# A change to a kernel

A Trainium2 kernel in Tile for eight cores. Each change is traced through the code before it is run; then its result is given, and at the end why.

## The inputs

From the reference program:

~~~python
D_MODEL = 1024
BATCH = 1
SEQ = 256
DEPTH = 1
N_Q_HEADS = 8
N_KV_HEADS = 4
GQA_GROUP = N_Q_HEADS // N_KV_HEADS
HEAD_DIM = 128
WINDOW = 128
BLOCK = 128
N_HALO = -(-WINDOW // BLOCK)
NEG_INF = -1e30
CONV_CH = D_MODEL
CONV_WIDTH = 31
CONV_PAD = (CONV_WIDTH - 1) // 2
CONV_IN_W = 2 * CONV_CH
Q_W = N_Q_HEADS * HEAD_DIM
KV_W = N_KV_HEADS * HEAD_DIM
GATE_W = 2 * D_MODEL
Q_OFF = CONV_IN_W
K_OFF = Q_OFF + Q_W
V_OFF = K_OFF + KV_W
G_OFF = V_OFF + KV_W
IN_WIDTH = G_OFF + GATE_W
N_GROUPS = 4
EXPERTS_PER_GROUP = 8
N_EXPERTS = N_GROUPS * EXPERTS_PER_GROUP
TOP_K = 2
EXPERT_HIDDEN = D_MODEL // 4
LN_EPS = 1e-5
DEEPNORM_ALPHA = (2.0 * DEPTH) ** 0.25
DEEPNORM_BETA = (8.0 * DEPTH) ** -0.25
kernel_name = "hybrid_conv_swa_hmoe_encoder"
_drawn_inputs = setup_float32
def setup_float32(seed: int = 0) -> dict:
    key = jax.random.key(0)
    ks = jax.random.split(key, 24)
    L, D = DEPTH, D_MODEL
    f32 = jnp.float32
    def nrm(k, shape, scale):
        return jax.random.normal(k, shape, f32) * scale
    x = nrm(ks[0], (BATCH, SEQ, D), 1.0)
    w_in = nrm(ks[1], (L, D, IN_WIDTH), D ** -0.5)
    w_in = w_in.at[:, :, V_OFF:V_OFF + KV_W].multiply(DEEPNORM_BETA)
    return {
        "x": x,
        "w_in": w_in,
        "b_gate": nrm(ks[2], (L, GATE_W), 0.02),
        "w_dw": nrm(ks[3], (L, CONV_WIDTH, CONV_CH), CONV_WIDTH ** -0.5),
        "b_dw": nrm(ks[4], (L, CONV_CH), 0.02),
        "conv_ln_g": 1.0 + nrm(ks[5], (L, CONV_CH), 0.02),
        "conv_ln_b": nrm(ks[6], (L, CONV_CH), 0.02),
        "w_conv_proj": nrm(ks[7], (L, CONV_CH, D), CONV_CH ** -0.5),
        "attn_sink": nrm(ks[8], (L, N_Q_HEADS), 0.5),
        "w_attn_proj": nrm(ks[9], (L, Q_W, D), Q_W ** -0.5),
        "w_out": nrm(ks[10], (L, D, D), D ** -0.5 * DEEPNORM_BETA),
        "ln1_g": 1.0 + nrm(ks[11], (L, D), 0.02),
        "ln1_b": nrm(ks[12], (L, D), 0.02),
        "w_router_group": nrm(ks[13], (L, D, N_GROUPS), D ** -0.5),
        "b_router_group": nrm(ks[14], (L, N_GROUPS), 0.01),
        "w_router_expert": nrm(ks[15], (L, D, N_EXPERTS), D ** -0.5),
        "b_router_expert": nrm(ks[16], (L, N_EXPERTS), 0.01),
        "w_gate_up": nrm(ks[17], (L, N_EXPERTS, D, 2 * EXPERT_HIDDEN), D ** -0.5),
        "w_down": nrm(ks[18], (L, N_EXPERTS, EXPERT_HIDDEN, D), EXPERT_HIDDEN ** -0.5 * DEEPNORM_BETA),
        "ln2_g": 1.0 + nrm(ks[19], (L, D), 0.02),
        "ln2_b": nrm(ks[20], (L, D), 0.02),
    }
def setup_float32(seed=0):
    import zlib
    import numpy as np
    out = dict(_drawn_inputs(seed))
    spreads = {}
    factors = {'b_gate': 8.0,
     'b_dw': 7.782,
     'conv_ln_g': 8.0,
     'conv_ln_b': 8.0,
     'attn_sink': 42.046,
     'b_router_group': 5.963,
     'b_router_expert': 17.347,
     'ln2_g': 8.122,
     'ln2_b': 8.38}
    for name, (base, spread) in spreads.items():
        noise = np.random.default_rng([zlib.crc32(name.encode()), seed]).standard_normal(out[name].shape)
        drawn = base * np.exp(spread * noise) if base else spread * noise
        out[name] = __import__('jax').numpy.asarray(drawn.astype(out[name].dtype))
    for name, factor in factors.items():
        out[name] = (out[name] * factor).astype(out[name].dtype)
    return out
def setup_inputs():
    return {k: jnp.asarray(v).astype(jnp.bfloat16) for k, v in setup_float32(0).items()}
~~~

## The kernel

This version passes the check below. Parts that the changes do not touch are left out, as marked.

~~~python
import numpy as np
import concourse.bass as bass
from concourse import mybir
BF = mybir.dt.bfloat16
HF = mybir.dt.float16
F32 = mybir.dt.float32
I32 = mybir.dt.int32
ACT = mybir.ActivationFunctionType
ALU = mybir.AluOpType
AX = mybir.AxisListType
ET = mybir.EngineType
ALL8 = ("core_a", "core_b", "hbm")
ALPHA = 2.0 ** 0.25
EPS = 1e-5
GROUPS = [list(range(8))]
CAP = 64
def input_shard_spec():
    return {
        "w_dw": (None, None, ALL8),
        "b_dw": (None, ALL8),
        "w_conv_proj": (None, None, ALL8),
        "w_attn_proj": (None, None, ALL8),
        "w_out": (None, ALL8, None),
        "attn_sink": (None, ALL8),
        "w_router_group": (None, ALL8, None),
        "w_router_expert": (None, ALL8, None),
    }
def kernel(tc, ins, outs):
    nc = tc.nc
    pid = nc.sync.partition_id()
    slopes = np.repeat((2.0 ** -np.arange(1, 9, dtype=np.float32))[:, None], 128, axis=1)
    slope_tab = nc.inline_tensor(np.ascontiguousarray(slopes.astype(np.float32)))
    w_in = ins["w_in"][0].rearrange("(k p) n -> p k n", p=128)
    def after(inst, dep):
        tc.add_manual_dep(
            inst.ins, dep.ins.name,
            mybir.DependencyInfo(mybir.DependencyClass.Sync, mybir.DependencyReason.DATA),
            reason="keep the DMA queues free for the exchange",
        )
    with (
        tc.tile_pool(name="sb", bufs=1) as sb,
        tc.tile_pool(name="wk", bufs=3) as wk,
        tc.tile_pool(name="ov", bufs=1) as ov,
        tc.tile_pool(name="ps", bufs=4, space=bass.MemoryType.PSUM) as ps,
        tc.tile_pool(name="psb", bufs=1, space=bass.MemoryType.PSUM) as psb,
    ):
        def S(shape, dt, name):
            return sb.tile(shape, dt, name=name)
        def G(shape, dt, name):
            return ps.tile(shape, dt, name=name, tag="g")
        def B4(i, shape, dt, name):
            return psb.tile(shape, dt, name=name, tag=f"b{i}")
# ... lines 53 to 57 left out
        x1t = [S([128, 8, 128], HF, f"x1t{b}") for b in range(2)]
        wr = S([128, 8, 36], BF, "wr")
        mk = S([128, 2, 4], BF, "mk")
        cw = S([128, 2, 4], F32, "cw")
        m_rx = [S([128, 2, 4, 128], HF, f"m_rx{i}") for i in range(2)]
        f_all = [S([128, 4, 128], BF, f"f_all{i}") for i in range(4)]
        shared = [h_rx, st_rx, s_all, o_all, *y_rx, *x1t, wr, mk, cw, *m_rx, *f_all]
        with (
            tc.collective(replica_groups=GROUPS, shared_outs=[t[:] for t in shared], sems=16) as cc,
            tc.manual_schedule(engines={ET.PE, ET.DVE, ET.Activation, ET.Pool, ET.SP}),
        ):
            (sem_h, sem_st, sem_s, sem_o, sem_y0, sem_y1, sem_x, sem_k, sem_c, sem_m0, sem_m1, sem_w, *sem_f) = cc.sems
            def bcast(dst, src, sem, **kw):
                n = cc.remote_dma_broadcast_einops(dst, src, remote_sem=sem, **kw)
                return n, cc.last_trigger
            x_sb = S([128, 2, 1024], BF, "x_sb")
            nc.sync.dma_start(out=x_sb[:, 0, :], in_=ins["x"][0, 0:128, :])
            nc.scalar.dma_start(out=x_sb[:, 1, :], in_=ins["x"][0, 128:256, :])
            V = S([16, 256], BF, "V")
            nc.vector.memset(V[:], 0.0)
            onesf = S([128, 512], BF, "onesf")
            nc.vector.memset(onesf[:], 1.0)
            nc.scalar.dma_start(
                out=V[:].rearrange("p (a c) -> p a c", c=64)[:, 0:4:3, :],
                in_=ins["w_dw"][0, 0:31:2, :].rearrange("p (a c) -> p a c", c=64))
            nc.scalar.dma_start(out=V[0:15, 64:192], in_=ins["w_dw"][0, 1:31:2, :])
            def wslice(off, name, parts=1, dep=None):
                t = S([128, 8, 128], BF, name)
                w = 8 // parts
                for i in range(parts):
                    d = nc.sync.dma_start(out=t[:, i * w:(i + 1) * w, :], in_=w_in[:, i * w:(i + 1) * w, bass.ds(off, 128)])
                    if dep is not None and i == 0:
                        after(d, dep)
                return t
            w_g = wslice(pid * 128 + 1024, "w_g", 2)
            w_a = wslice(pid * 128, "w_a", 2)
            bdr = S([1, 128], BF, "bdr")
            nc.sync.dma_start(out=bdr[:], in_=ins["b_dw"][:, :])
            kvo = (pid // 2) * 128
            w_q = wslice(pid * 128 + 2048, "w_q")
            slope = S([128, 1], F32, "slope")
            nc.sync.dma_start(out=slope[:], in_=slope_tab[bass.ds(pid, 1), :].rearrange("a p -> p a"))
            sink_b = S([128, 1], BF, "sink_b")
            nc.sync.dma_start(out=sink_b[:], in_=ins["attn_sink"][0].partition_broadcast(128))
            w_k = wslice(kvo + 3072, "w_k")
            gbc = S([8, 6, 128], BF, "gbc")
            gb = S([128, 6, 128], BF, "gb")
            def load_affine(i0, i1):
                for i in range(i0, i1):
                    nme = ["conv_ln_g", "conv_ln_b", "ln1_g", "ln1_b", "ln2_g", "ln2_b"][i]
                    nc.sync.dma_start(out=gbc[:, i, :], in_=ins[nme][0].rearrange("(j c) -> j c", c=128))
            load_affine(0, 2)
            w_v = wslice(kvo + 3584, "w_v")
            load_affine(2, 6)
            wrs = S([128, 36], BF, "wrs")
            nc.sync.dma_start(out=wrs[:, 0:4], in_=ins["w_router_group"][0])
            nc.sync.dma_start(out=wrs[:, 4:36], in_=ins["w_router_expert"][0])
            vecs = S([2, 128], BF, "vecs")
            nc.sync.dma_start(out=vecs[:], in_=ins["b_gate"][0].rearrange("(k c p) -> k c p", k=2, p=128)[:, bass.ds(pid, 1), :])
            dist = S([128, 2, 256], F32, "dist")
            nc.gpsimd.iota(dist[:], pattern=[[-128, 2], [1, 256]], base=0, channel_multiplier=-1, allow_small_or_imprecise_dtypes=True)
            ident = S([128, 128], BF, "ident")
            nc.gpsimd.affine_select(out=ident[:], in_=onesf[:, 0:128], pattern=[[1, 128]], compare_op=ALU.is_equal, fill=0.0, base=0, channel_multiplier=-1)
            qi = S([128, 128], I32, "qi")
            nc.gpsimd.iota(qi[:], pattern=[[1, 128]], base=128, channel_multiplier=-1)
            tri = S([128, 128], BF, "tri")
            nc.gpsimd.affine_select(out=tri[:], in_=onesf[:, 0:128], pattern=[[1, 128]], compare_op=ALU.is_gt, fill=0.0, base=0, channel_multiplier=-1)
            slot = S([128, 256 - CAP], F32, "slot")
            nc.gpsimd.iota(slot[:], pattern=[[1, 256 - CAP]], base=0, channel_multiplier=0, allow_small_or_imprecise_dtypes=True)
            sj0 = S([8, 128], BF, "sj0")
            nc.gpsimd.affine_select(out=sj0[:], in_=onesf[0:8, 0:128], pattern=[[1, 128]], compare_op=ALU.is_ge, fill=0.0, base=0, channel_multiplier=-16)
            sj = S([8, 128], BF, "sj")
            nc.gpsimd.affine_select(out=sj[:], in_=sj0[:], pattern=[[-1, 128]], compare_op=ALU.is_ge, fill=0.0, base=15, channel_multiplier=16)
            mhalf = S([128, 2], F32, "mhalf")
            nc.gpsimd.memset(mhalf[:], -0.5)
# ... lines 133 to 135 left out
            HP = S([128, 2, 288], HF, "HP")
            nc.vector.memset(HP[:], 0.0)
            nc.vector.scalar_tensor_tensor(out=dist[:], in0=dist[:], scalar=-1.0, in1=dist[:], op0=ALU.mult, op1=ALU.max)
            far = S([128, 2, 256], F32, "far")
# ... lines 140 to 143 left out
            for i in range(3):
                nc.tensor.matmul(warm[:], lhsT=onesf[:, 0:128], rhs=onesf[:], start=True, stop=True)
            PAD = 0
            for i in range(PAD):
                nc.tensor.matmul(warm[:, 0:4], lhsT=onesf[:, 0:128], rhs=onesf[:, 0:4], start=True, stop=True)
            xT = S([128, 8, 256], BF, "xT")
            tps = []
            for b in range(2):
# ... lines 152 to 154 left out
                for i in range(2):
# ... lines 156 to 158 left out
                    else:
                        nc.scalar.copy(o, tp[i][:])
            vps = G([128, 2, 16], BF, "vps")
            for h in range(2):
# ... lines 163 to 165 left out
            DG = [S([128, 16, 64], BF, f"DG{h}") for h in range(2)]
            def diag(eng, h, a, b):
                eng.tensor_tensor(
                    out=DG[h][:, a:b, :], in0=id2[:].unsqueeze(1).to_broadcast([128, b - a, 64]),
                    in1=vT[:, h, a:b].unsqueeze(2).to_broadcast([128, b - a, 64]), op=ALU.mult)
            diag(nc.vector, 0, 0, 16)
            diag(nc.gpsimd, 1, 8, 16)
            diag(nc.vector, 1, 0, 8)
            def proj(w, name):
                p = G([128, 256], F32, name)
                for k in range(8):
                    nc.tensor.matmul(p[:], lhsT=w[:, k, :], rhs=xT[:, k, :], start=(k == 0), stop=(k == 7))
                return p
            gp = proj(w_g, "gp")
            th = S([128, 256], F32, "th")
            nc.scalar.activation(th[:], gp[:], ACT.Tanh, scale=0.5)
            ap_ = proj(w_a, "ap")
            bdp = B4(2, [128, 128], F32, "bdp")
            nc.tensor.matmul(bdp[:], lhsT=onesf[0:1, 0:128], rhs=bdr[:], start=True, stop=True)
            for h in range(2):
                r = slice(64 * h, 64 * h + 64)
                nc.vector.scalar_tensor_tensor(out=HP[r, h, 15:271], in0=th[r, :], scalar=1.0, in1=ap_[r, :], op0=ALU.add, op1=ALU.mult)
                q = slice(64 - 64 * h, 128 - 64 * h)
                nc.vector.tensor_copy(HP[q, h, 14:270], HP[r, h, 15:271])
            cp = [B4(b, [128, 2, 64], F32, f"cp{b}") for b in range(2)]
            for h in range(2):
                for b in range(2):
                    for p in range(16):
                        nc.tensor.matmul(cp[b][:, h, :], lhsT=HP[:, h, bass.DynSlice(2 * p + b, 128, step=2)], rhs=DG[h][:, p, :],
                                         start=(h == 0 and p == 0), stop=(p == 15), skip_group_check=True)
            bdw = S([128, 128], BF, "bdw")
            nc.scalar.copy(bdw[:], bdp[:])
            nslope = S([128, 1], F32, "nslope")
            nc.vector.tensor_scalar(out=nslope[:], in0=slope[:], scalar1=-(128.0 ** 0.5), scalar2=None, op0=ALU.mult)
            bias = S([128, 2, 256], F32, "bias")
            nc.vector.scalar_tensor_tensor(out=bias[:], in0=dist[:], scalar=nslope[:, 0:1], in1=far[:], op0=ALU.mult, op1=ALU.add)
            sink = S([128, 1], F32, "sink")
            nc.vector.tensor_copy(sink[:], sink_b[:])
            identh = S([128, 128], HF, "identh")
            nc.gpsimd.tensor_copy(identh[:], ident[:])
            q1 = S([128, 128], I32, "q1")
            nc.vector.tensor_scalar(out=q1[:], in0=qi[:], scalar1=15, scalar2=None, op0=ALU.bitwise_and)
            Qm = S([128, 128], F32, "Qm")
            nc.vector.tensor_scalar(out=Qm[:], in0=q1[:], scalar1=0, scalar2=1.0 / 1024, op0=ALU.is_equal, op1=ALU.mult)
            h_tx = S([128, 2, 128], HF, "h_tx")
            st_tx = S([128, 4], F32, "st_tx")
            jk = S([128, 128], F32, "jk")
            for b in range(2):
                h_near = nc.vector.scalar_tensor_tensor(
                    out=h_tx[:, b, :], in0=cp[b][:].rearrange("p h c -> p (h c)"), scalar=1.0, in1=bdw[:],
                    op0=ALU.mult, op1=ALU.add, accum_out=st_tx[:, b:b + 1])
                nc.scalar.activation(jk[:], h_tx[:, b, :], ACT.Square, accum_out=st_tx[:, 2 + b:3 + b])
            n, h_sent = bcast(h_rx[:].rearrange("p b c -> p (b c)"), h_tx[:].rearrange("p b c -> p (b c)"), sem_h, rearrange="R (S q) f -> S (R q) f")
            cc.wait_inc(sem_h, n, acquire=[h_rx[:]])
            n, _ = bcast(st_rx[:], st_tx[:], sem_st, rearrange="R (S q) f -> S (R q) f")
            cc.wait_inc(sem_st, n, acquire=[st_rx[:]])
            n, _ = bcast(wr[:], wrs[:], sem_w, repeat="R p n -> S p R n")
            cc.wait_inc(sem_w, n, acquire=[wr[:]])
            def whole(n, name, pat, dep=None):
                t = S([128, 8, 128], BF, name)
                d = nc.sync.dma_start(out=t[:], in_=ins[n][0].rearrange(pat, k=8))
                if dep is not None:
                    after(d, dep)
                return t
            w_ga = wslice(pid * 128 + 5120, "w_ga", dep=h_near)
            w_gc = wslice(pid * 128 + 4096, "w_gc")
            wcp = whole("w_conv_proj", "wcp", "(k p) n -> p k n")
            wo = S([128, 1024], BF, "wo")
            nc.sync.dma_start(out=wo[:], in_=ins["w_out"][0])
            qp = proj(w_q, "qp")
            qT = S([128, 256], HF, "qT")
            nc.scalar.copy(qT[:], qp[:])
            def affine(i):
                gbp = B4(2 + i, [128, 3, 128], F32, f"gbp{i}")
                nc.tensor.matmul(gbp[:].rearrange("p i c -> p (i c)"), lhsT=sj[:], rhs=gbc[:, 3 * i:3 * i + 3, :].rearrange("p i c -> p (i c)"), start=True, stop=True)
                nc.scalar.copy(gb[:, 3 * i:3 * i + 3, :], gbp[:])
            affine(0)
            def ln_stats(stats, nm_, pool_pow=False):
                sp_ = G([128, 4], F32, nm_ + "sp")
                nc.tensor.matmul(sp_[:], lhsT=Qm[:], rhs=stats, start=True, stop=True)
                sv = S([128, 4], F32, nm_ + "sv")
                nc.vector.tensor_add(sv[:], sp_[:], eps4[:])
                mu = sv[:, 0:2]
                va = S([128, 2], F32, nm_ + "va")
                nc.vector.scalar_tensor_tensor(out=va[:], in0=mu, scalar=-1.0, in1=mu, op0=ALU.mult, op1=ALU.mult)
                rs = S([128, 2], F32, nm_ + "rs")
                if pool_pow:
                    vb = S([128, 2], F32, nm_ + "vb")
                    nc.vector.tensor_add(vb[:], va[:], sv[:, 2:4])
                    nc.gpsimd.tensor_tensor(out=rs[:], in0=vb[:], in1=mhalf[:], op=ALU.pow)
                else:
                    for b in range(2):
                        nc.scalar.activation(rs[:, b:b + 1], sv[:, 2 + b:3 + b], ACT.Sqrt, bias=va[:, b:b + 1])
                return mu, rs
            def ln_center(z, mu, gi, nm_, sd=None):
                zc = S([128, 2, 128], F32, nm_ + "zc")
                for b in range(2):
                    nc.vector.scalar_tensor_tensor(out=zc[:, b, :], in0=z[b], scalar=mu[:, b:b + 1], in1=gb[:, gi, :], op0=ALU.subtract, op1=ALU.mult)
                if sd is not None:
                    nc.vector.reciprocal(sd[:], sd[:])
                return zc
            def ln_out(zc, rs, gi, out_ap, b):
                return nc.vector.scalar_tensor_tensor(out=out_ap, in0=zc[:, b, :], scalar=rs[:, b:b + 1], in1=gb[:, gi + 1, :], op0=ALU.mult, op1=ALU.add)
            kp = G([128, 256], F32, "kp")
            for k in range(3):
                nc.tensor.matmul(kp[:], lhsT=w_k[:, k, :], rhs=xT[:, k, :], start=(k == 0), stop=False)
            mu, rs = ln_stats(st_rx[:], "cl", True)
            for k in range(3, 8):
                nc.tensor.matmul(kp[:], lhsT=w_k[:, k, :], rhs=xT[:, k, :], start=False, stop=(k == 7))
            kT = S([128, 256], HF, "kT")
            nc.scalar.copy(kT[:], kp[:])
            zc = ln_center([h_rx[:, b, :] for b in range(2)], mu, 0, "cl")
            sp = G([128, 2, 256], F32, "sp")
            for b in range(2):
                nc.tensor.matmul(sp[:, b, :], lhsT=qT[:, b * 128:(b + 1) * 128], rhs=kT[:], start=True, stop=True)
            vp = G([128, 2, 128], F32, "vp")
            for b in range(2):
# ... lines 283 to 291 left out
            dg = S([128, 2, 128], HF, "dg")
            def scores(b):
                nc.vector.tensor_tensor_reduce(out=sc[:, b, :], in0=sp[:, b, :], in1=bias[:, b, :], scale=128.0 ** -0.5, scalar=sink[:, 0:1], op0=ALU.add, op1=ALU.max, accum_out=mx[:, b:b + 1])
                nc.vector.tensor_scalar(out=nm[:, b:b + 1], in0=mx[:, b:b + 1], scalar1=-1.0, scalar2=None, op0=ALU.mult)
            ga = proj(w_ga, "ga")
            rd = [S([128, 1], F32, f"rd{b}") for b in range(2)]
            def probs(b):
                nc.scalar.activation(pe[:, b, :], sc[:, b, :], ACT.Exp, bias=nm[:, b:b + 1], accum_out=den[:, b:b + 1])
                nc.scalar.activation(es[:, b:b + 1], nm[:, b:b + 1], ACT.Exp, bias=sink[:, 0:1])
            def normalizer(b):
                nc.vector.tensor_add(rd[b][:], den[:, b:b + 1], es[:, b:b + 1])
                nc.vector.reciprocal(rd[b][:], rd[b][:])
                nc.vector.tensor_scalar(out=dg[:, b, :], in0=identh[:], scalar1=rd[b][:, 0:1], scalar2=None, op0=ALU.mult)
# ... lines 305 to 310 left out
                ln_out(zc, rs, 0, hn[:, b, :], b)
                nc.scalar.activation(ht[:, b, :], hn[:, b, :], ACT.Tanh, scale=0.5)
            scores(1)
            stp = G([128, 2, 128], HF, "stp")
            s_tx = S([128, 8, 16, 2], HF, "s_tx")
            for b in range(2):
                nc.vector.scalar_tensor_tensor(out=s2[:, b, :], in0=ht[:, b, :], scalar=1.0, in1=hn[:, b, :], op0=ALU.add, op1=ALU.mult)
                nc.tensor.transpose(stp[:, b, :], s2[:, b, :], identh[:])
            probs(1)
            normalizer(0)
            s_near = nc.vector.tensor_scalar(
                out=s_tx[:].rearrange("c j q b -> c b j q"), in0=stp[:].rearrange("c b (j q) -> c b j q", q=16),
                scalar1=0.5, scalar2=None, op0=ALU.mult)
            n, s_sent = bcast(s_all[:], s_tx[:].rearrange("c j q b -> c j (q b)"), sem_s, repeat="R p k t -> S p R k t")
            cc.wait_inc(sem_s, n, acquire=[s_all[:]])
            wap = whole("w_attn_proj", "wap", "(p k) n -> p k n", s_near)
            normalizer(1)
            nc.scalar.copy(v_sb[:], vp[:])
            tpp = [G([128, 256], F32, f"tpp{j}") for j in range(2)]
            gc = proj(w_gc, "gc")
            for b in range(2):
                for j in range(2):
                    nc.tensor.matmul(tpp[j][:, b * 128:(b + 1) * 128], lhsT=pe[:, b, j * 128:(j + 1) * 128], rhs=dg[:, b, :], start=(b == 0), stop=True, skip_group_check=True)
            pT = S([128, 2, 256], HF, "pT")
            nc.vector.tensor_copy(pT[:, 0, :], tpp[0][:])
            nc.scalar.copy(pT[:, 1, :], tpp[1][:])
            op_ = B4(3, [128, 256], F32, "op")
            for j in range(2):
                o_near = nc.tensor.matmul(op_[:], lhsT=v_sb[:, j, :], rhs=pT[:, j, :], start=(j == 0), stop=(j == 1))
            o_tx = S([128, 256], HF, "o_tx")
            nc.vector.tensor_copy(o_tx[:], op_[:])
            n, o_sent = bcast(o_all[:], o_tx[:], sem_o, repeat="R (a k) t -> S (R a) k t", sizes={"k": 8})
            cc.wait_inc(sem_o, n, acquire=[o_all[:]])
            xo = S([128, 2, 128], BF, "xo")
            xov = ins["x"][0].rearrange("(r q b) (j c) -> r j q b c", q=16, b=2, c=128)
            for b in range(2):
                d = nc.sync.dma_start(out=xo[:, b, :], in_=xov[bass.ds(pid, 1), :, :, b, :][0])
                if b == 0:
                    after(d, o_near)
            br = S([1, 36], BF, "br")
            nc.sync.dma_start(out=br[:, 0:4], in_=ins["b_router_group"][:, :])
            nc.sync.dma_start(out=br[:, 4:36], in_=ins["b_router_expert"][:, :])
            E = S([128, 8 * 144], BF, "E")
            nc.gpsimd.memset(E[:], 0.0)
            nc.gpsimd.tensor_scalar(
                out=E[:].rearrange("p (j r) -> p j r", r=144)[:, :, 0:16],
                in0=q1[:].rearrange("p (j r) -> p j r", r=16), scalar1=0, scalar2=None, op0=ALU.is_equal)
            xoa = S([128, 2, 128], HF, "xoa")
            nc.gpsimd.tensor_scalar(out=xoa[:], in0=xo[:], scalar1=ALPHA, scalar2=None, op0=ALU.mult)
            wgu_all = S([128, 4, 8, 512], BF, "wgu")
            wdn_all = S([128, 4, 2, 1024], BF, "wdn")
            wgu = [wgu_all[:, e] for e in range(4)]
            wdn = [wdn_all[:, e] for e in range(4)]
            pieces = []
            for e in range(4):
                src = ins["w_gate_up"][0].rearrange("e (k p) n -> e p k n", p=128)
                for i in range(4):
                    pieces.append((wgu[e][:, 2 * i:2 * i + 2, :], src, e, slice(2 * i, 2 * i + 2)))
                src = ins["w_down"][0].rearrange("e (k p) n -> e p k n", p=128)
                for i in range(2):
                    c = slice(512 * i, 512 * i + 512)
                    pieces.append((wdn[e][:, :, c], src[:, :, :, c], e, slice(0, 2)))
            def load_experts(k, dep=None):
                for i in range(k):
                    if not pieces:
                        return
                    dst, src, e, sl = pieces.pop(0)
                    d = nc.sync.dma_start(out=dst, in_=src[bass.ds(pid + 8 * e, 1)][0, :, sl, :])
                    if i == 0 and dep is not None:
                        after(d, dep)
            load_experts(4)
            def keep_warm(k, n=128):
                w = G([128, 512], F32, "kw")
                for i in range(k * 512 // n):
                    nc.tensor.matmul(w[:, 0:n], lhsT=onesf[:, 0:128], rhs=onesf[:, 0:n], start=True, stop=True)
            cop = G([128, 8, 32], F32, "cop")
            for k in range(8):
                nc.tensor.matmul(cop[:], lhsT=wcp[:, k, :], rhs=s_all[:, :, k, :], start=(k == 0), stop=(k == 7))
            tg = [S([128, 256], F32, f"tg{i}") for i in range(2)]
            gbT = G([128, 2], BF, "gbT")
            nc.tensor.transpose(gbT[:], vecs[:], ident[0:2, 0:2])
            gbias = S([128, 2], F32, "gbias")
            nc.scalar.activation(gbias[:], gbT[:], ACT.Copy, scale=0.5)
            nc.scalar.activation(tg[1][:], ga[:], ACT.Tanh, scale=0.5, bias=gbias[:, 1:2])
            nc.scalar.activation(tg[0][:], gc[:], ACT.Tanh, scale=0.5, bias=gbias[:, 0:1])
            affine(1)
            nc.scalar.activation(jk[:, 0:2], gbias[:], ACT.Sqrt, scale=0.0)
            mix = [S([128, 256], HF, f"mix{i}") for i in range(3)]
            nc.vector.scalar_tensor_tensor(out=mix[0][:], in0=tg[0][:], scalar=1.0, in1=cop[:].rearrange("p a b -> p (a b)"), op0=ALU.add, op1=ALU.mult)
            keep_warm(3)
            aop = G([128, 256], F32, "aop")
            for k in range(8):
                nc.tensor.matmul(aop[:], lhsT=wap[:, k, :], rhs=o_all[:, k, :], start=(k == 0), stop=(k == 7))
            nc.vector.scalar_tensor_tensor(out=mix[1][:], in0=tg[1][:], scalar=1.0, in1=aop[:], op0=ALU.add, op1=ALU.mult)
            nc.vector.tensor_add(mix[2][:], mix[0][:], mix[1][:])
            keep_warm(3)
            yp = [B4(i, [128, 512], F32, f"yp{i}") for i in range(4)]
            mv = mix[2][:].rearrange("c (p b) -> c b p", b=2)
            for hf in range(2):
                for b in range(2):
                    nc.tensor.matmul(yp[2 * hf + b][:], lhsT=mv[:, b, :], rhs=wo[:, hf * 512:hf * 512 + 512], start=True, stop=True)
            def exchange(bk, tx, rx, sems, scale):
                for hf in range(2):
                    s0 = scale if isinstance(scale, float) else scale[:, 0:1]
                    s1 = scale if isinstance(scale, float) else scale[:, 1:2]
                    nc.vector.tensor_scalar(out=tx[hf][:, 0, :], in0=bk[2 * hf][:], scalar1=s0, scalar2=None, op0=ALU.mult)
                    near = nc.scalar.activation(tx[hf][:, 1, :], bk[2 * hf + 1][:], ACT.Copy, scale=s1)
                    n, t = bcast(rx[hf][:].rearrange("p b j c -> p (b j c)"), tx[hf][:].rearrange("p b c -> p (b c)"), sems[hf], rearrange="R (S q) f -> S (R q) f")
                    cc.wait_inc(sems[hf], n, acquire=[rx[hf][:]])
                return near
            y_tx = [S([128, 2, 512], HF, f"y_tx{i}") for i in range(2)]
            y_sent = exchange(yp, y_tx, y_rx, [sem_y0, sem_y1], 0.5)
            load_experts(5, y_sent)
            def fold(rx, res, nm_):
                fo = [G([128, 128], F32, nm_ + str(b)) for b in range(2)]
                for b in range(2):
                    nc.tensor.matmul(fo[b][:], lhsT=identh[:], rhs=res[:, b, :], start=True, stop=False)
                for h in range(2):
                    for b in range(2):
                        for j in range(4):
                            nc.tensor.matmul(fo[b][:], lhsT=E[:, (4 * h + j) * 128:(4 * h + j + 1) * 128], rhs=rx[h][:, b, j, :], start=False, stop=(h == 1 and j == 3))
                fp = [t[:] for t in fo]
                st = S([128, 4], F32, nm_ + "st")
# ... lines 434 to 438 left out
                fp = [zz[:, 0, :], fp[1]]
                return fp, st
            keep_warm(5, 64)
            fp, st = fold(y_rx, xoa, "f1")
# ... lines 443 to 448 left out
            for b in range(2):
                d = ln_out(zc, sd, 2, x1h[:, b, :], b)
                if b == 0:
                    x_near = d
                k, x_sent = bcast(x1t[b][:], x1h[:, b, :], sem_x, repeat="R (j q) c -> S (R q) j c", sizes={"q": 16})
                n += k
            cc.wait_inc(sem_x, n, acquire=[x1t[0][:], x1t[1][:]])
            load_experts(1, x_near)
            x1T = S([128, 8, 2, 16], HF, "x1T")
            for b in range(2):
# ... lines 459 to 461 left out
            lp = G([32, 36], F32, "lp")
            nc.tensor.matmul(lp[:], lhsT=onesf[0:1, 0:32], rhs=br[:], start=True, stop=False)
            for j in range(8):
                nc.tensor.matmul(lp[:], lhsT=x1T[:, j].rearrange("c b q -> c (b q)"), rhs=wr[:, j, :], start=False, stop=(j == 7))
            gmax = S([32, 1], F32, "gmax")
            nc.vector.tensor_reduce(out=gmax[:], in_=lp[:, 0:4], axis=AX.X, op=ALU.max)
# ... lines 468 to 475 left out
            nc.vector.tensor_scalar(out=k_tx[:].rearrange("p e g -> p g e"), in0=em[:], scalar1=top[:, 1:2], scalar2=None, op0=ALU.is_ge)
            n, k_sent = bcast(mk[:], k_tx[:].rearrange("p e g -> p (e g)"), sem_k, rearrange="R (b q) (S g) -> S (R q) b g", sizes={"b": 2, "q": 16})
            cc.wait_inc(sem_k, n, acquire=[mk[:]])
            load_experts(99, k_near)
            keep_warm(5)
            nmx = S([32, 2], F32, "nmx")
# ... lines 482 to 491 left out
            pp = G([128, 2, 4], F32, "pp")
            nc.tensor.matmul(pp[:], lhsT=tri[:], rhs=mk[:], start=True, stop=False, skip_group_check=True)
            nc.tensor.matmul(pp[:, 1, :], lhsT=onesf[:, 0:128], rhs=mk[:, 0, :], start=False, stop=True, skip_group_check=True)
            cnt = G([128, 4], F32, "cnt")
            for b in range(2):
# ... lines 497 to 503 left out
            P = [Pall[:, :, 2 * t:2 * t + 2, :] for t in range(2)]
# ... lines 505 to 511 left out
            nc.vector.tensor_scalar(out=c_tx[:].rearrange("p e g -> p g e"), in0=exm[:].rearrange("p (g e) -> p g e", e=8), scalar1=rr[:, 0:1], scalar2=None, op0=ALU.mult)
            n, c_sent = bcast(cw[:], c_tx[:].rearrange("p e g -> p (e g)"), sem_c, rearrange="R (b q) (S g) -> S (R q) b g", sizes={"b": 2, "q": 16})
            cc.wait_inc(sem_c, n, acquire=[cw[:]])
            xa1 = S([128, 2, 128], HF, "xa1")
            nc.scalar.activation(xa1[:], x1h[:], ACT.Copy, scale=ALPHA)
            ci = S([128, 1], I32, "ci")
            thr = S([128, 3], F32, "thr")
            nc.gpsimd.iota(thr[:], pattern=[[CAP, 3]], base=CAP, channel_multiplier=0, allow_small_or_imprecise_dtypes=True)
            wtok = S([128, 2], F32, "wtok")
            xg = S([128, 8, 4 * CAP], HF, "xg")
            for i in range(4):
# ... lines 523 to 528 left out
                else:
                    nc.scalar.copy(xg[:, 2 * i:2 * i + 2, :], gps[:])
            over = S([128, 4, 3], F32, "over")
            nc.vector.tensor_tensor(out=over[:], in0=cnt[:].unsqueeze(2).to_broadcast([128, 4, 3]), in1=thr[:].unsqueeze(1).to_broadcast([128, 4, 3]), op=ALU.is_gt)
# ... lines 533 to 547 left out
            def block_slots(n, pool):
                sel = pool.tile([128, 3, 12], F32, name="sel", tag="sel")
                nc.vector.tensor_scalar(out=sel[:, 0, :], in0=slot[:, 1:13], scalar1=tops[:, 0, bass.ds(n, 1)], scalar2=None, op0=ALU.is_equal)
                nc.vector.tensor_tensor(out=sel[:, 1:3, :], in0=posx[:].rearrange("p b e i -> p b (e i)"), in1=sel[:, 0:1, :].to_broadcast([128, 2, 12]), op=ALU.mult)
                pw = pool.tile([128, 2], F32, name="pw", tag="pw")
                nc.vector.tensor_reduce(out=pw[:], in_=sel[:, 1:3, :], axis=AX.X, op=ALU.add)
                Pw = pool.tile([128, 2, CAP], BF, name="Pw", tag="Pw")
                nc.vector.tensor_tensor(out=Pw[:], in0=pw[:].unsqueeze(2).to_broadcast([128, 2, CAP]), in1=slot[:, 0:CAP].unsqueeze(1).to_broadcast([128, 2, CAP]), op=ALU.is_equal)
                return Pw
            Pw0 = block_slots(0, wk)
            def swiglu(g, u, shape, tag, wk=wk):
                t = wk.tile(shape, F32, name="mt", tag="mt" + tag)
                nc.scalar.activation(t[:], g, ACT.Silu)
                act = wk.tile(shape, HF, name="act", tag="act" + tag)
                nc.vector.tensor_mul(act[:], t[:], u)
                return act
            def gate_up(e, order=[(k, j) for j in range(4) for k in range(8)]):
                gu = G([128, 4, CAP], F32, f"gu{e}")
                for n, (k, j) in enumerate(order):
                    nc.tensor.matmul(gu[:, j, :], lhsT=wgu[e][:, k, j * 128:(j + 1) * 128], rhs=xg[:, k, e * CAP:e * CAP + CAP],
                                     start=(k == 0 and (j == 0 or order[0][0] == order[1][0] - 1)), stop=(k == 7), skip_group_check=True)
                    if n % 8 == 7:
                        yield
                a = swiglu(gu[:, 0:2, :], gu[:, 2:4, :], [128, 2, CAP], "")
                yield [a[:, i, :] for i in range(2)]
            mp = [B4(i, [128, 512], F32, f"mp{i}") for i in range(4)]
            PT = [S([128, 2, 128], BF, f"PT{t}") for t in range(2)]
            def down_pair(t, acts, order, w=256):
                ys = [S([128, 512], HF, f"ys{t}{hf}") for hf in range(2)]
                ysl = [G([128, w], F32, f"ysl{t}{q}") for q in range(1024 // w)]
                for i, hb, qs in order:
                    for q in qs:
                        nc.tensor.matmul(ysl[q][CAP * i:CAP * i + CAP, :], lhsT=acts[i][hb], rhs=wdn[2 * t + i][:, hb, q * w:q * w + w],
                                         start=(hb == 0), stop=(hb == 1), skip_group_check=True)
                for q, y in enumerate(ysl):
                    (nc.vector.tensor_copy, nc.scalar.copy)[q % 2](ys[q * w // 512][:, q * w % 512:q * w % 512 + w], y[:])
                return ys
            def scatter(pt, ys, start, stop):
                for hf in range(2):
                    for b in range(2):
                        nc.tensor.matmul(mp[2 * hf + b][:], lhsT=pt[:, b, :], rhs=ys[hf][:], start=start, stop=stop, skip_group_check=True)
# ... lines 589 to 600 left out
            def left_over(n, Pw, between=None):
                step = (lambda: next(between)) if between is not None else (lambda: None)
                xw = ov.tile([128, 8, CAP], HF, name="xw", tag="xw")
# ... lines 604 to 618 left out
                PTw = ov.tile([CAP, 2, 128], BF, name="PTw", tag="PTw")
# ... lines 620 to 624 left out
                aw = ov.tile([128, 2, CAP], HF, name="aw", tag="aw")
                nc.vector.tensor_copy(aw[:], awp[:])
                yw = [ov.tile([CAP, 512], HF, name=f"yw{hf}", tag=f"yw{hf}") for hf in range(2)]
# ... lines 628 to 632 left out
                scatter(PTw, yw, False, True)
            def last_pair(stop):
                ys1 = down_pair(1, acts[2:4], [(0, 0, [0, 1]), (0, 1, [0, 1])] + [(i, hb, [q + 2 * (1 - i)]) for hb in range(2) for q in range(2) for i in (1, 0)] + [(1, 0, [2, 3]), (1, 1, [2, 3])])
                yield
                scatter(PT[1], ys1, False, stop)
                yield
# ... lines 639 to 655 left out
            for b in range(2):
                ln_out(zc, sd, 4, x2[:, b, :], b)
                for i in range(2):
                    fv = f_all[2 * b + i]
                    n, _ = bcast(fv[:], x2[64 * i:64 * i + 64, b, :], sem_f[2 * b + i], repeat="R (j q) c -> S (R q) j c", sizes={"q": 16})
                    cc.wait_inc(sem_f[2 * b + i], n, acquire=[fv[:]])
        for b in range(2):
            for i in range(2):
# ... lines 664 to 666 left out
~~~

## The check

Each version is built for the chip and then run in the instruction-level simulator with its race detector on. The run must end, and the outputs must be finite and agree with the reference within bounds. A version can fail by a data race, a semaphore race, a deadlock, NaN or inf, wrong values, a read of memory that it has not written, or a refusal by the build. The simulator fills memory that was never written with NaN and refuses most reads of bytes that still belong to an earlier tile. Tile gives a tile its slot at its first write; tiles of one tag take their slots in the order in which the code first writes them, while other ready work may be reordered; a deadlock over slots is found when the kernel is built. The race detector takes semaphore waits and drains, with what follows from them, as order. Queue order serves between TensorE's matmuls and transposes, except in the row-tile case below; on another engine it does not order a compute instruction's write after an earlier compute instruction's read, whatever the distance. It also counts as data races, when nothing orders them, two engines on one PSUM bank and 32-partition quadrant, reads included; two matmuls from different row tiles of one tiling mode into one bank and quadrant; and two Pool instructions in which different Q7 cores both read or both write the same 16 partitions, the cores being counted from each operand's start partition. A wait on an engine's compute instruction covers its earlier compute instructions. Most reads of SBUF or PSUM bytes last written under another tensor's name are refused, padding included.

## Change 1, to the kernel above

~~~diff
--- before.py
+++ after.py
@@ -108,10 +108,9 @@
                     nc.sync.dma_start(out=gbc[:, i, :], in_=ins[nme][0].rearrange("(j c) -> j c", c=128))
             load_affine(0, 2)
             w_v = wslice(kvo + 3584, "w_v")
-            load_affine(2, 6)
-            wrs = S([128, 36], BF, "wrs")
-            nc.sync.dma_start(out=wrs[:, 0:4], in_=ins["w_router_group"][0])
-            nc.sync.dma_start(out=wrs[:, 4:36], in_=ins["w_router_expert"][0])
+            w_ga = S([128, 8, 128], BF, "w_ga")
+            gav = w_in[:, :, bass.ds(pid * 128 + 5120, 128)]
+            nc.sync.dma_start(out=w_ga[:, 0:4, :], in_=gav[:, 0:4, :])
             vecs = S([2, 128], BF, "vecs")
             nc.sync.dma_start(out=vecs[:], in_=ins["b_gate"][0].rearrange("(k c p) -> k c p", k=2, p=128)[:, bass.ds(pid, 1), :])
             dist = S([128, 2, 256], F32, "dist")
@@ -191,7 +190,7 @@
             for h in range(2):
                 for b in range(2):
                     for p in range(16):
-                        nc.tensor.matmul(cp[b][:, h, :], lhsT=HP[:, h, bass.DynSlice(2 * p + b, 128, step=2)], rhs=DG[h][:, p, :],
+                        cp_near = nc.tensor.matmul(cp[b][:, h, :], lhsT=HP[:, h, bass.DynSlice(2 * p + b, 128, step=2)], rhs=DG[h][:, p, :],
                                          start=(h == 0 and p == 0), stop=(p == 15), skip_group_check=True)
             bdw = S([128, 128], BF, "bdw")
             nc.scalar.copy(bdw[:], bdp[:])
@@ -219,19 +218,43 @@
             cc.wait_inc(sem_h, n, acquire=[h_rx[:]])
             n, _ = bcast(st_rx[:], st_tx[:], sem_st, rearrange="R (S q) f -> S (R q) f")
             cc.wait_inc(sem_st, n, acquire=[st_rx[:]])
-            n, _ = bcast(wr[:], wrs[:], sem_w, repeat="R p n -> S p R n")
-            cc.wait_inc(sem_w, n, acquire=[wr[:]])
             def whole(n, name, pat, dep=None):
                 t = S([128, 8, 128], BF, name)
                 d = nc.sync.dma_start(out=t[:], in_=ins[n][0].rearrange(pat, k=8))
                 if dep is not None:
                     after(d, dep)
                 return t
-            w_ga = wslice(pid * 128 + 5120, "w_ga", dep=h_near)
+            after(nc.sync.dma_start(out=w_ga[:, 4:8, :], in_=gav[:, 4:8, :]), cp_near)
             w_gc = wslice(pid * 128 + 4096, "w_gc")
             wcp = whole("w_conv_proj", "wcp", "(k p) n -> p k n")
             wo = S([128, 1024], BF, "wo")
             nc.sync.dma_start(out=wo[:], in_=ins["w_out"][0])
+            wap = whole("w_attn_proj", "wap", "(p k) n -> p k n")
+            xo = S([128, 2, 128], BF, "xo")
+            xov = ins["x"][0].rearrange("(r q b) (j c) -> r j q b c", q=16, b=2, c=128)
+            for b in range(2):
+                nc.sync.dma_start(out=xo[:, b, :], in_=xov[bass.ds(pid, 1), :, :, b, :][0])
+            wgu_all = S([128, 4, 8, 512], BF, "wgu")
+            wdn_all = S([128, 4, 2, 1024], BF, "wdn")
+            wgu = [wgu_all[:, e] for e in range(4)]
+            wdn = [wdn_all[:, e] for e in range(4)]
+            pieces = []
+            for e in range(4):
+                src = ins["w_gate_up"][0].rearrange("e (k p) n -> e p k n", p=128)
+                for i in range(4):
+                    pieces.append((wgu[e][:, 2 * i:2 * i + 2, :], src, e, slice(2 * i, 2 * i + 2)))
+                src = ins["w_down"][0].rearrange("e (k p) n -> e p k n", p=128)
+                for i in range(2):
+                    c = slice(512 * i, 512 * i + 512)
+                    pieces.append((wdn[e][:, :, c], src[:, :, :, c], e, slice(0, 2)))
+            def load_experts(k, dep=None):
+                for i in range(k):
+                    if not pieces:
+                        return
+                    dst, src, e, sl = pieces.pop(0)
+                    d = nc.sync.dma_start(out=dst, in_=src[bass.ds(pid + 8 * e, 1)][0, :, sl, :])
+                    if i == 0 and dep is not None:
+                        after(d, dep)
             qp = proj(w_q, "qp")
             qT = S([128, 256], HF, "qT")
             nc.scalar.copy(qT[:], qp[:])
@@ -323,7 +346,14 @@
                 scalar1=0.5, scalar2=None, op0=ALU.mult)
             n, s_sent = bcast(s_all[:], s_tx[:].rearrange("c j q b -> c j (q b)"), sem_s, repeat="R p k t -> S p R k t")
             cc.wait_inc(sem_s, n, acquire=[s_all[:]])
-            wap = whole("w_attn_proj", "wap", "(p k) n -> p k n", s_near)
+            load_experts(1, s_near)
+            load_affine(2, 6)
+            wrs = S([128, 36], BF, "wrs")
+            nc.sync.dma_start(out=wrs[:, 0:4], in_=ins["w_router_group"][0])
+            nc.sync.dma_start(out=wrs[:, 4:36], in_=ins["w_router_expert"][0])
+            br = S([1, 36], BF, "br")
+            nc.sync.dma_start(out=br[:, 0:4], in_=ins["b_router_group"][:, :])
+            nc.sync.dma_start(out=br[:, 4:36], in_=ins["b_router_expert"][:, :])
             normalizer(1)
             nc.scalar.copy(v_sb[:], vp[:])
             tpp = [G([128, 256], F32, f"tpp{j}") for j in range(2)]
@@ -341,15 +371,8 @@
             nc.vector.tensor_copy(o_tx[:], op_[:])
             n, o_sent = bcast(o_all[:], o_tx[:], sem_o, repeat="R (a k) t -> S (R a) k t", sizes={"k": 8})
             cc.wait_inc(sem_o, n, acquire=[o_all[:]])
-            xo = S([128, 2, 128], BF, "xo")
-            xov = ins["x"][0].rearrange("(r q b) (j c) -> r j q b c", q=16, b=2, c=128)
-            for b in range(2):
-                d = nc.sync.dma_start(out=xo[:, b, :], in_=xov[bass.ds(pid, 1), :, :, b, :][0])
-                if b == 0:
-                    after(d, o_near)
-            br = S([1, 36], BF, "br")
-            nc.sync.dma_start(out=br[:, 0:4], in_=ins["b_router_group"][:, :])
-            nc.sync.dma_start(out=br[:, 4:36], in_=ins["b_router_expert"][:, :])
+            n, _ = bcast(wr[:], wrs[:], sem_w, repeat="R p n -> S p R n")
+            cc.wait_inc(sem_w, n, acquire=[wr[:]])
             E = S([128, 8 * 144], BF, "E")
             nc.gpsimd.memset(E[:], 0.0)
             nc.gpsimd.tensor_scalar(
@@ -357,28 +380,7 @@
                 in0=q1[:].rearrange("p (j r) -> p j r", r=16), scalar1=0, scalar2=None, op0=ALU.is_equal)
             xoa = S([128, 2, 128], HF, "xoa")
             nc.gpsimd.tensor_scalar(out=xoa[:], in0=xo[:], scalar1=ALPHA, scalar2=None, op0=ALU.mult)
-            wgu_all = S([128, 4, 8, 512], BF, "wgu")
-            wdn_all = S([128, 4, 2, 1024], BF, "wdn")
-            wgu = [wgu_all[:, e] for e in range(4)]
-            wdn = [wdn_all[:, e] for e in range(4)]
-            pieces = []
-            for e in range(4):
-                src = ins["w_gate_up"][0].rearrange("e (k p) n -> e p k n", p=128)
-                for i in range(4):
-                    pieces.append((wgu[e][:, 2 * i:2 * i + 2, :], src, e, slice(2 * i, 2 * i + 2)))
-                src = ins["w_down"][0].rearrange("e (k p) n -> e p k n", p=128)
-                for i in range(2):
-                    c = slice(512 * i, 512 * i + 512)
-                    pieces.append((wdn[e][:, :, c], src[:, :, :, c], e, slice(0, 2)))
-            def load_experts(k, dep=None):
-                for i in range(k):
-                    if not pieces:
-                        return
-                    dst, src, e, sl = pieces.pop(0)
-                    d = nc.sync.dma_start(out=dst, in_=src[bass.ds(pid + 8 * e, 1)][0, :, sl, :])
-                    if i == 0 and dep is not None:
-                        after(d, dep)
-            load_experts(4)
+            load_experts(4, o_near)
             def keep_warm(k, n=128):
                 w = G([128, 512], F32, "kw")
                 for i in range(k * 512 // n):
~~~

### Trace

1. Hunks, in order.
   - Hunk 1: the early `load_affine(2, 6)` and the `wrs` loads go; `w_ga` [128, 8, 128] BF is allocated and its k slices 0 to 3 are loaded.
   - Hunk 2: the last conv matmul is named `cp_near`.
   - Hunk 3: the `wr` broadcast (`sem_w`) goes. `w_ga` slices 4 to 7 load after `cp_near`; `wap`, `xo`, the expert buffers, `pieces` and `load_experts` move here.
   - Hunk 4: after the `s_all` broadcast come `load_experts(1, s_near)`, `load_affine(2, 6)`, `wrs` and `br`.
   - Hunk 5: the `xo` and `br` loads leave; the `wr` broadcast arrives after the `o_all` one.
   - Hunk 6: the expert setup leaves, and `load_experts(4)` becomes `load_experts(4, o_near)`.

2. `w_ga`. The writes are `w_ga[:, 0:4, :]` and `w_ga[:, 4:8, :]`. The view `gav` is `w_in[:, :, bass.ds(pid * 128 + 5120, 128)]`, of shape [128, 8, 128], so both halves match at [128, 4, 128]. The offset 5120 is G_OFF (4096) plus 1024, as in the removed `wslice`. The reader is `ga = proj(w_ga, "ga")`, which runs k = 0 to 7 and follows both DMAs in the code. All eight slices are written under that name before the read.

3. `cp_near`. Could the name be unset at `after(..., cp_near)`? The loops run h = 0, 1, b = 0, 1, p = 0 to 15, so it ends as the matmul of (1, 1, 15), assigned above its use. That matmul needs `HP` and `DG`, which come from `w_g`, `w_a`, `x` and `w_dw`; the SP queue issues or precedes all of those before the waiting DMA. No cycle arises there.

4. `wap`, `xo` and the experts. `wap` is written by one DMA with the same pattern `"(p k) n -> p k n"` and read only in `aop`. `xo` is written for b = 0 and 1 and read by the `xoa` instruction on Pool. Both writes now come earlier, into new tiles. The removed waits (`s_near` for `wap`, `o_near` for `xo`) were described by `after` as keeping the DMA queues free; neither guarded bytes that something else used.

5. Expert pieces. There are 4 × (4 + 2) = 24. The calls now take 1, 4, 5, 1 and then 99, so 11 go first and the last call drains 13. Order and destinations in `pieces` are unchanged, so every piece is still loaded once. `s_near` and `o_near` are assigned before the calls that use them. The sizes of the tiles do not change, so there is no space growth.

6. `wr`. `wrs` is fully written, columns 0 to 3 and 4 to 35, in hunk 4. The broadcast `bcast(wr[:], wrs[:], sem_w, ...)` comes afterwards, with its `cc.wait_inc(sem_w, n, acquire=[wr[:]])` directly after it. `n` is then overwritten by later broadcasts only after that wait used it. The reader is the `lp` matmul with `rhs=wr[:, j, :]`, much later. `sem_w` still has one broadcast and one wait. `br` is also written before the first `lp` matmul.

7. `gbc` needs its slices counted. The tile is [8, 6, 128], and `load_affine(i0, i1)` fills `gbc[:, i, :]` for i in `range(i0, i1)`. The early `load_affine(0, 2)` fills i = 0 (`conv_ln_g`) and i = 1 (`conv_ln_b`). The deferred call fills i = 2 (`ln1_g`), 3, 4 and 5. Who reads which slices, and where?

8. `affine(i)` reads `gbc[:, 3 * i:3 * i + 3, :]`. For i = 0 that is slices 0, 1 and 2; for i = 1 it is 3, 4 and 5. The groups hold three slices, while the load is cut at two. `affine(1)` stands after the gate activations, past the deferred load, and its three slices are written by then.

9. Does `affine(0)` also follow the deferred load? It stands right after `nc.scalar.copy(qT[:], qp[:])`, ahead of `ln_stats`, the scores and `probs`. The deferred `load_affine(2, 6)` stands after `cc.wait_inc(sem_s, n, acquire=[s_all[:]])`, well below. Before the change both loads were above. Now the matmul with `lhsT=sj[:]` and `rhs=gbc[:, 0:3, :]` moves 384 columns on 8 partitions, of which columns 256 to 383 have no writer in front of them.

10. Could dependency tracking or reordering put the load first? Tile records dependencies in the order of the code, so the read followed by the write of slice 2 is a write-after-read pair: the later DMA is made to wait for the matmul. The body is also under `tc.manual_schedule` for all five engines. In addition the SP queue reaches that DMA only after `load_experts(1, s_near)`. `s_near` needs `stp`, hence `hn`, hence `ln_out(zc, rs, 0, ...)`, hence `ln_center(..., 0, "cl")`, which reads `gb[:, 0, :]`, a product of `affine(0)`'s copy. The data chain itself therefore puts the read first on every schedule.

11. Could slice 2 hold something harmless? `gbc` comes from `sb`, with bufs=1 and its own name as tag; none of the printed lines clears it. The omitted stretches cannot be quoted, but the tile's printed writers are only these DMAs. Its 256 bytes per partition on 8 partitions are unwritten when TensorE reads them, so they hold the simulator's NaN fill.

12. Consequence downstream. If the read were let through, the sum over 8 partitions of `sj` times NaN would fill `gbp[:, 2, :]`; zeros in `sj` do not remove a NaN. `nc.scalar.copy(gb[:, 0:3, :], gbp[:])` would carry it to `gb[:, 2, :]`, and `affine(1)` writes only `gb[:, 3:6, :]`, so nothing would repair it. The printed `ln_out(zc, sd, 2, ...)` needs a `zc` for layer norm 1, whose centre step uses index 2 by `ln_center`'s pattern; that call itself is in left-out lines.

13. Remaining places. The deferred DMAs into `gbc` slices 2 to 5 and the earlier PE read of slices 0 to 2 are ordered by the tracked dependency, so no race is expected. The DMA wait on PE points backward, so it closes no cycle. The operands are ordinary DMAs on SP, legal for SBUF.

14. Weighing. One fault is found, and it is certain on every schedule: `affine(0)` reads `gbc[:, 2, :]` before its first write. The bad read comes first. The forecast is a failure as a read of never-written memory; a report naming the NaN instead is the nearest alternative.

Verdict before the run: it reads memory that it has not written, or goes out of bounds (chance of passing: 3 in 100).

### Result

The version read memory that it had not written, or went out of bounds.

~~~text
concourse.bass_interp.WorkerFailure: Worker process crashed during simulation: 1 (exit code 1), 2 (exit code 1), 3 (exit code 1), 4 (exit code 1), 5 (exit code 1), 6 (exit code 1), 7 (exit code 1), 8 (exit code 1)
Worker 1 raised RuntimeError: Attempt to read data for sbuf tensor gbc_159 (id: 33) accessed memory that's partially uninitialized
(The other workers' errors are in this exception's `raised`, and on stderr.)
~~~

## Trying a fix

Steps 7 to 9 of the trace found this fault. The message's `gbc_159` is the tile `gbc` [8, 6, 128], and "partially uninitialized" fits the operand `gbc[:, 0:3, :]` of `affine(0)`: slices 0 and 1 are written, slice 2 (`ln1_g`) is not. The repair tried here writes slice 2 above that matmul.

~~~diff
--- before.py
+++ after.py
@@ -107,5 +107,5 @@
                     nme = ["conv_ln_g", "conv_ln_b", "ln1_g", "ln1_b", "ln2_g", "ln2_b"][i]
                     nc.sync.dma_start(out=gbc[:, i, :], in_=ins[nme][0].rearrange("(j c) -> j c", c=128))
-            load_affine(0, 2)
+            load_affine(0, 3)
             w_v = wslice(kvo + 3584, "w_v")
             w_ga = S([128, 8, 128], BF, "w_ga")
@@ -348,5 +348,5 @@
             cc.wait_inc(sem_s, n, acquire=[s_all[:]])
             load_experts(1, s_near)
-            load_affine(2, 6)
+            load_affine(3, 6)
             wrs = S([128, 36], BF, "wrs")
             nc.sync.dma_start(out=wrs[:, 0:4], in_=ins["w_router_group"][0])
~~~

The early call now writes slices 0, 1 and 2 before `affine(0)` reads them, and the deferred call writes 3, 4 and 5 before `affine(1)`. Each slice is still loaded once, no tile grows, and the deferred DMAs no longer touch bytes that `affine(0)` reads. The risk left is a second fault that the crash hid, in the moved `wr` broadcast or the earlier loads; steps 2 to 6 show none. Chance of passing: 90 in 100.

The patched version passed the check.

The run confirms that `gbc` is written before each read and that no second fault was hidden; the patched version was not run on a chip. The patch cures the fault by writing slice 2 ahead of `affine(0)`. It gives up the deferral of one of the four moved `gbc` loads, `ln1_g`, whose DMA now stands on the SP queue ahead of `w_v`.

## Why change 1 failed

Most reads of a tile, this matmul's among them, need every slice that they take written above them in the code. The three-slice read is in `affine`: `gbc[:, 3 * i:3 * i + 3, :]`. Before the change the early `load_affine(2, 6)` protected the third of those slices.

The version was not run on a chip; by the code its result would be wrong there too, since `gb[:, 2, :]` would be made from whatever bytes lay in SBUF in place of the first layer norm's gain, and `affine(1)` writes only slices 3 to 5.

The trace in hindsight. The forecast was right, by the real cause. Steps 7 to 10 decided it, and they hold. Recounted: 4 × (4 + 2) = 24 pieces; 1 + 4 + 5 + 1 = 11, leaving 13; 384 columns, of which 256 to 383 unwritten; 128 BF columns are 256 bytes. Step 3 is loose in one detail: `w_dw` and the second half of `x` are loaded from the Activation queue, not from SP; they still stand above the waiting DMA, so its finding of no cycle holds.

Step 12 rested partly on left-out lines for the layer norm 1 centre call, and said so; step 11 took slice 2 as unwritten from the printed writers alone, which the message bears out. The patched version, differing only in the bounds of the two `load_affine` calls, settles the doubts closed in steps 2 to 6 for the simulator. It does not test step 13's order between the read and the later write of slice 2, because that slice is now written before the read and not after it.

To carry over. When a load of part of a shared tile is moved later, compare the slices that each remaining earlier read takes with the slices still loaded above it; load groups and read groups may be cut at different indices.
